# A change to a kernel

A Trainium2 kernel in raw Bass. Each change is traced through the code before it is run; then its result is given, and at the end why.

## The inputs

From the reference program:

~~~python
D_MODEL = 1024
BATCH = 1
SEQ = 256
DEPTH = 1
POOL_WIDTH = 512
POOL_WINDOWS = (2, 4, 8, 16)
POOL_GROUPS = len(POOL_WINDOWS)
POOL_GROUP_WIDTH = POOL_WIDTH // POOL_GROUPS
N_HEADS = 8
HEAD_DIM = 64
ATTN_WIDTH = N_HEADS * HEAD_DIM
N_IDX_HEADS = 4
IDX_DIM = 64
IDX_SCALE = (IDX_DIM ** -0.5) * (N_IDX_HEADS ** -0.5)
ATTN_SCALE = HEAD_DIM ** -0.5
TOPK_MAX = 256
Q_BLOCK = 128
REL_BUCKETS = 32
REL_MAX_DIST = 128
N_BRANCHES = 2
N_EXPERTS = 32
TOP_K_EXPERTS = 4
D_FF = D_MODEL
SWIGLU_LIMIT = 7.0
SWIGLU_ALPHA = 1.702
RMS_EPS = 1e-5
NEG_BIG = -1e30
SPLIT_SIZES = (POOL_WIDTH, ATTN_WIDTH, ATTN_WIDTH, ATTN_WIDTH,
               N_IDX_HEADS * IDX_DIM, IDX_DIM, N_IDX_HEADS, N_BRANCHES * D_MODEL)
D_IN = sum(SPLIT_SIZES)
kernel_name = "hybrid_pool_dsa_gated_moe_block"
_drawn_inputs = setup_inputs
def setup_inputs(seed: int = 0) -> dict:
    key = jax.random.key(seed)
    ks = jax.random.split(key, 20)
    f32 = jnp.float32
    nrm = lambda k, shape, sc: jax.random.normal(k, shape, f32) * sc
    return {
        "x": nrm(ks[0], (BATCH, SEQ, D_MODEL), 1.0),
        "mix_norm": 1.0 + nrm(ks[1], (DEPTH, D_MODEL), 0.02),
        "w_in": nrm(ks[2], (DEPTH, D_MODEL, D_IN), D_MODEL ** -0.5),
        "pool_w": nrm(ks[3], (DEPTH, POOL_GROUPS, POOL_GROUP_WIDTH, POOL_GROUP_WIDTH), POOL_GROUP_WIDTH ** -0.5),
        "pool_scale": 1.0 + nrm(ks[4], (DEPTH, POOL_WIDTH), 0.1),
        "w_branch_pool": nrm(ks[5], (DEPTH, POOL_WIDTH, D_MODEL), POOL_WIDTH ** -0.5),
        "w_branch_attn": nrm(ks[6], (DEPTH, ATTN_WIDTH, D_MODEL), ATTN_WIDTH ** -0.5),
        "rel_bias": nrm(ks[7], (REL_BUCKETS, N_HEADS), 0.5),
        "w_out": nrm(ks[8], (DEPTH, D_MODEL, D_MODEL), D_MODEL ** -0.5),
        "ffn_norm": 1.0 + nrm(ks[9], (DEPTH, D_MODEL), 0.02),
        "w_router": nrm(ks[10], (DEPTH, D_MODEL, N_EXPERTS), D_MODEL ** -0.5),
        "b_router": nrm(ks[11], (DEPTH, N_EXPERTS), 0.01),
        "w1": nrm(ks[12], (DEPTH, N_EXPERTS, D_MODEL, 2 * D_FF), D_MODEL ** -0.5),
        "b1": nrm(ks[13], (DEPTH, N_EXPERTS, 2 * D_FF), 0.01),
        "w2": nrm(ks[14], (DEPTH, N_EXPERTS, D_FF, D_MODEL), D_FF ** -0.5),
        "b2": nrm(ks[15], (DEPTH, N_EXPERTS, D_MODEL), 0.01),
        "final_norm": 1.0 + nrm(ks[16], (D_MODEL,), 0.02),
    }
def setup_inputs(seed=0):
    import zlib
    import numpy as np
    out = dict(_drawn_inputs(seed))
    spreads = {}
    factors = {'b1': 8.0, 'b2': 8.0, 'final_norm': 2.854}
    for name, (base, spread) in spreads.items():
        noise = np.random.default_rng([zlib.crc32(name.encode()), seed]).standard_normal(out[name].shape)
        drawn = base * np.exp(spread * noise) if base else spread * noise
        out[name] = __import__('jax').numpy.asarray(drawn.astype(out[name].dtype))
    for name, factor in factors.items():
        out[name] = (out[name] * factor).astype(out[name].dtype)
    return out
~~~

## The kernel

This version passes the check below. Parts that the changes do not touch are left out, as marked.

~~~python
import concourse.bass as bass
from concourse import mybir
from contextlib import ExitStack
import math
import numpy as np
P = 128
SEQ, D = 256, 1024
TB = SEQ // P
KD = D // P
HALF = 512
POOL_WINDOWS = (2, 4, 8, 16)
NH, DH = 8, 64
NIH, DI = 4, 64
TOPK = SEQ // 4
BUCKETS, MAX_DIST = 32, 128
NE, TOPE = 32, 4
F = D
LIMIT, ALPHA, EPS = 7.0, 1.702, 1e-5
NEG_BIG = -1e30
MASKED, TAKEN = -3.0e38, -3.3e38
SLOTS = 64
# ... lines 22 to 26 left out
SLOT = 2048
FRING = 3
PIECE = SLOT // 2
# ... lines 30 to 33 left out
STEPS = 12
CHUNK = 2 * SLOT
CHUNKS = 6
PLACES = 10
GROUP = 4
GROUPS = NE // GROUP
PAIRS = NE // 2
QUADS = 4
TURNS = GROUP * STEPS // 4 // QUADS
FIRST = 2
K_ID, K_TRI, K_ONE, K_IOTA, K_FOLD, K_BAND = 0, 128, 256, 384, 448, 488
N_CONST = K_BAND + 12 * 128
R_MASK, R_COMB, R_COUNT = 5, 9, 11
def hybrid_block(nc, x, x_cols, w_idx, w_front, pool_w, pool_scale, rel_bias,
# ... lines 48 to 53 left out
    with ctx:
# ... lines 55 to 60 left out
        def at(name, off, n, dt=f32, parts=P):
            assert off + n <= floats, (name, off + n, floats)
            return nc.alloc_sbuf_tensor_at(name, [parts, n], dt, offset=base + 4 * off)[:, :]
# ... lines 64 to 69 left out
        ident, tri = cst[:, K_ID:K_ID + P], cst[:, K_TRI:K_TRI + P]
# ... lines 71 to 74 left out
        ysh = nc.alloc_sbuf_tensor_at("ysh", [P, D], f32r, offset=base + 4 * o_gffn)[:, :].rearrange("p (c n) -> p c n", c=2)
# ... lines 76 to 108 left out
        bg = at("bg", o1 + 2048, HALF, f32r)
        b2s = r1[0:2 * NE, 2560:3072]
        xgT = [r1[:, o:o + 1024].rearrange("p (k s) -> p k s", k=KD) for o in (3072, 4352)]
        gTh = at("gTh", o1 + 4096, SEQ, f32r)
        gTl = at("gTl", o1 + 7296, SEQ, f32r)
        gclip = r1[:, 5376:5888]
        act = r1[:, 5888:6400]
        actT = gclip
        assert o_xs - o_wr >= HALF
        ysl = [at("ysl0", o1 + 6400, HALF, f32r), at("ysl1", o_wr, HALF, f32r)]
# ... lines 119 to 121 left out
        iota_r = r1[:, 7232:7296]
        o_masks = top[0]
# ... lines 124 to 137 left out
        rep8 = rt[:, 176:192].rearrange("p (b e) -> p b e", b=2)
        emask = rt[:, 192:256].rearrange("p (b e) -> p b e", b=2)
        eexp = rt[:, 256:320].rearrange("p (b e) -> p b e", b=2)
        comb = rt[:, 320:386].rearrange("p (b e) -> p b e", b=2)
        posn = rt[:, 386:454].rearrange("p (b e) -> p b e", b=2)
        cmax = rt[0:1, 454:455]
        uclip = rt[:, 464:976]
        b1s = rt[:, 464:1488].rearrange("p (i n) -> p i n", i=2)
        pick = rt[:, 976:1232].rearrange("p (b s) -> p b s", b=TB)
        gpick = rt[:, 1232:1488].rearrange("p (b s) -> p b s", b=TB)
# ... lines 148 to 153 stand in the diff
        o_ring = top[0]
        ring = new("ring", FRING * SLOT).rearrange("p (r n) -> p r n", r=FRING)
        o_early = top[0]
        top[0] += 2 * CHUNK
        o_gates = top[0]
        gates = new("gates", TB * 2 * D).rearrange("p (i b c) -> p i b c", i=2, b=TB)
        skew = at("skew", o_gates, SEQ)[0:NH, :]
        xcm = at("xcm", o_gates + KD * SEQ - KD, KD + KD * SEQ)
        mcol, xc = xcm[:, 0:KD], xcm[:, KD:].rearrange("p (k t) -> p k t", k=KD)
        o_split = top[0]
# ... lines 164 to 171 left out
        bu = new("bu", HALF, f32r)
        bank = [ctx.enter_context(nc.psum_tensor(f"bank{i}", [P, HALF], f32)) for i in range(8)]
        GA, UA, GATHER, YT = bank[0:4]
# ... lines 175 to 178 left out
        chunk_loaded = [sem(f"chunk_loaded{i}") for i in range(PLACES)]
        quad_loaded = [sem(f"quad_loaded{i}") for i in range(QUADS)]
        chunks_used = sem("chunks_used")
# ... lines 182 to 212 left out
        counts_done = sem("counts_done")
        combT_done, combT_ready = sem("combT_done"), sem("combT_ready")
        count_ready = sem("count_ready")
        sel_ready = sem("sel_ready")
        pick_ready, gather_done, xgT_ready = sem("pick_ready"), sem("gather_done"), sem("xgT_ready")
        gpick_ready, gT_done, gT_ready = sem("gpick_ready"), sem("gT_done"), sem("gT_ready")
        gclip_ready, sig_ready, act_ready = sem("gclip_ready"), sem("sig_ready"), sem("act_ready")
        uclip_ready, gu_ready = sem("uclip_ready"), sem("gu_ready")
        actT_done, actT_ready = sem("actT_done"), sem("actT_ready")
        y_high, y_low, scattered = sem("y_high"), sem("y_low"), sem("scattered")
# ... lines 223 to 228 stand in the diff
        out_saved = sem("out_saved")
        END = FIRST * GROUP * CHUNKS
        first = [o_early, o_early + CHUNK, o_masks, o_gates, o_bias, o_bias + CHUNK, o_split, o_split + CHUNK, o_hT, o_xs]
        assert len(first) == PLACES and o_masks + SLOT == o3 and o_xs + SLOT == o1 and o_early == o_bias + 2 * CHUNK
        place = [at(f"place{i}", off, CHUNK) for i, off in enumerate(first)]
        quad = [at(f"quad{i}", o_bias + 2 * i * CHUNK, 2 * CHUNK) for i in range(QUADS)]
        order = [c % PLACES for c in range(END - 2 * QUADS)] + [0, 1, 4, 5, 3, 6, 7, 8]
        plan = []
        for c, i in enumerate(order):
            uses = [n for n in range(c) if order[n] == i]
            plan.append((i, len(uses) + 1, uses[-1] if uses else None))
        halves = plan[END - 2 * QUADS:]
        slots = [(first[halves[2 * n][0]] - o_bias) // (2 * CHUNK) for n in range(QUADS)]
        assert sorted(slots) == list(range(QUADS))
        for n, (i, _, _) in enumerate(halves):
# ... lines 244 to 252 left out
        def _(sp):
            def load(use, src, n):
                if use >= FRING:
                    sp.wait_ge(low_ready, 2 * (use - FRING) + 2)
                sp.dma_start(ring[:, use % FRING, 0:n], src).then_inc(ring_loaded[use % FRING], 16)
            def chunk(e, j, slot, loaded):
                sp.dma_start(slot, w12[e, j // 2, :, (j % 2) * CHUNK:(j % 2 + 1) * CHUNK]).then_inc(loaded, 16)
            for i in range(2):
                part = slice(i * (KD + 4 * SEQ), KD + 4 * (i + 1) * SEQ)
                sp.dma_start(xcm[:, part], x_cols[:, part]).then_inc(xc_loaded[i], 16)
                load(i, w_idx[i, :, :], 4 * N_IDX)
            sp.dma_start(cst, consts[:, 0:K_BAND]).then_inc(cst_loaded, 16)
            sp.dma_start(hot, bucket_hot).then_inc(table_loaded, 16)
            sp.dma_start(table, rel_bias).then_inc(table_loaded, 16)
            for b in range(TB):
                sp.dma_start(xs[:, b, :], x[b * P:(b + 1) * P, :]).then_inc(x_loaded[b], 16)
            for use in range(2, N_PIECES // 2):
                if use == 24:
                    sp.wait_ge(hmax_ready, 2 * NH)
                    sp.wait_ge(piece_used, P_BA)
# ... lines 273 to 286 left out
            for c in range(3, END):
                if c < PLACES:
                    for signal, n in former_use[c - 3]:
                        sp.wait_ge(signal, n)
                else:
                    sp.wait_ge(chunks_used, 2 * plan[c][2] + 2)
                chunk(c // CHUNKS, c % CHUNKS, place[plan[c][0]], chunk_loaded[plan[c][0]])
            def load_group(r, g):
                for c in range(TURNS * QUADS):
                    i = slots[c % QUADS]
                    sp.wait_ge(chunks_used, (r * NE + g * GROUP) * STEPS + 4 * (c - QUADS + 1))
# ... lines 298 to 315 stand in the diff
                with sp.Fori(1, ROUNDS) as r:
                    with sp.Fori(0, GROUPS) as g:
                        load_group(r, g)
            for b, c, ready, n in ((0, 1, out_ready, 1), (1, 1, h_ready, TB + 1),
                                   (1, 0, out_ready, 2), (0, 0, h_ready, TB + 2)):
                half = slice(c * HALF, (c + 1) * HALF)
                sp.wait_ge(ready, n)
                sp.dma_start(out[b * P:(b + 1) * P, half], hs[:, b, half]).then_inc(out_saved, 16)
            sp.wait_ge(out_saved, 16 * 4)
        @block.gpsimd
        def _(pool):
# ... lines 327 to 350 left out
            for n, q in enumerate(ORDER):
# ... lines 352 to 354 left out
                nc.gpsimd.tensor_tensor(m, m, gates[:, 1, q // 2, half], ALU.add).then_inc(merged, 1)
# ... lines 356 to 358 left out
            pool.wait_ge(chunks_used, gain_free)
            pool.dma_start(gfin, final_norm.partition_broadcast(P)).then_inc(gfin_loaded, 16)
        @block.scalar
        def _(a):
            def squares(i, order):
                for n, q in enumerate(order):
# ... lines 365 to 370 left out
                    else:
                        a.wait_ge(scattered, 4 * PAIRS - 3 + n)
# ... lines 373 to 376 left out
            def root(i, b):
                a.wait_ge(var_ready, 2 * i + b + 1)
                nc.scalar.activation(std[:, b:b + 1], var[:, b:b + 1], ACT.Sqrt, scale=1.0 / D).then_inc(std_ready, 1)
            def fetch_root_table():
                nc.scalar.activation(warm[:, 0:1], warm[:, 1:2], ACT.Sqrt)
            def high(n):
# ... lines 383 to 386 left out
                nc.scalar.activation(piece_cols(wh[n % LOOK], n), ring_piece(n), ACT.Copy).then_inc(high_ready, 1)
# ... lines 388 to 393 left out
            def merged_high(banks):
                for j in banks:
                    a.wait_ge(tp_done, j + 1)
                    nc.scalar.activation(hTh[:, 2 * j:2 * j + 2, :],
                                         bank[j][:, :].rearrange("p (k t) -> p k t", k=2), ACT.Copy).then_inc(tp_high, 1)
# ... lines 399 to 403 left out
            def indexer_relu():
                for b in range(TB):
# ... lines 406 to 412 left out
                    for r in range(2):
                        src = bank[4 + 2 * b + r][:, :].rearrange("p (j s) -> p j s", j=2)[:, :, 0:n]
                        nc.scalar.activation(relu[:, r, :, 0:n], src, ACT.Relu,
                                             scale=float(DI ** -0.5 * NIH ** -0.5)).then_inc(relu_ready, 1)
            def group_out(g):
                a.wait_ge(piece_used, P_Q + 4 * (g + 1))
                for b in range(2):
                    src = bank[2 * (g % 2) + b][:, :]
                    pair = src.rearrange("p (b t) -> p b t", b=2)
# ... lines 422 to 427 left out
                    else:
                        if g == 4:
                            a.wait_ge(row_saved, 16)
                        nc.scalar.activation(gates[:, (g - 4) // 2, b, HALF * (g % 2):HALF * (g % 2 + 1)], src, ACT.Copy,
                                             scale=rstd[:, b:b + 1]).then_inc(half_evac, 1)
# ... lines 433 to 438 left out
            def mixed_high():
                a.wait_ge(poolw_loaded, 32)
                for g in range(4):
                    a.wait_ge(pool_done, 2 + g // 2 + 1)
                    nc.scalar.activation(mixh[:, g, :], bank[4 + g // 2][:, (g % 2) * SEQ:(g % 2 + 1) * SEQ], ACT.Copy,
                                         scale=pscale[:, g:g + 1]).then_inc(mix_high, 1)
# ... lines 445 to 453 left out
            def probs_transposed(h):
# ... lines 455 to 457 left out
                nc.scalar.activation(pT[:, h % 2, :], bank[4][:, 0:384], ACT.Copy).then_inc(pT_ready, 1)
            def attended_high(pr):
                a.wait_ge(pv_done, 2 * pr + 2)
                nc.scalar.activation(atth[:, pr, :], bank[5][:, 0:SEQ], ACT.Copy).then_inc(att_high, 1)
# ... lines 462 to 498 left out
            nc.scalar.activation(bg, b1s[:, 0, :], ACT.Copy).then_inc(b1_high, 1)
            nc.scalar.activation(bu, b1s[:, 1, :], ACT.Copy).then_inc(b1_high, 1)
            fetch_root_table()
            squares(1, ORDER)
            for j in (2, 3):
                a.wait_ge(tp_done, 4 + j + 1)
                nc.scalar.activation(xT[:, 2 * j:2 * j + 2, :],
                                     bank[j][:, :].rearrange("p (k t) -> p k t", k=2), ACT.Copy).then_inc(tp_evac, 1)
            for b in range(TB):
                root(1, b)
            a.wait_ge(parts_done, 1)
            nc.scalar.activation(parts, bank[2][:, 0:SEQ], ACT.Copy).then_inc(parts_ready, 1)
            a.wait_ge(nlmax_ready, 1)
            for b in range(TB):
                nc.scalar.activation(eexp[:, b, :], lg[:, b, 0:NE], ACT.Exp, bias=nlmax[:, b:b + 1])\
                    .then_inc(eexp_ready, 1)
            def copy_xgT(halves, h, buffer):
# ... lines 516 to 544 stand in the diff
                nc.scalar.activation(combT[half, :], bank[3][0:NE, 0:SEQ], ACT.Copy).then_inc(combT_ready, 1)
# ... lines 546 to 555 stand in the diff
                    for h in range(2):
                        copy_xgT(r * (2 * PAIRS + 2) + h + 1, h, 0)
                    with a.Fori(0, GROUPS) as g:
                        expert_group(r, g)
                a.wait_ge(scattered, ROUNDS * 4 * PAIRS)
            fetch_root_table()
            squares(2, (0, 2, 1, 3))
            for b in range(TB):
                root(2, b)
            for b, c, n in ((0, 1, 3), (1, 0, 2)):
# ... lines 566 to 568 left out
                nc.scalar.activation(hs[:, b, half], hs[:, b, half], ACT.Copy, scale=rstd[:, b:b + 1])                    .then_inc(out_ready, 1)
        @block.vector
        def _(v):
            def square_sum(i, b, squares_needed):
                v.wait_ge(squares_ready, 4 * i + squares_needed)
                nc.vector.tensor_scalar(var[:, b:b + 1], sq[:, 2 * b:2 * b + 1], sq[:, 2 * b + 1:2 * b + 2], D * EPS,
                                        ALU.add, ALU.add).then_inc(var_ready, 1)
# ... lines 576 to 590 left out
            def keys_indexed():
                v.wait_ge(piece_used, P_Q)
                v.wait_ge(rbc_ready, 1)
                for half in (slice(0, DI), slice(DI, 2 * DI)):
                    nc.vector.tensor_tensor(kiT[half, :], bank[5][0:DI, 0:SEQ], rbc[half, :], ALU.mult).then_inc(kiT_ready, 1)
            def keys_out():
                v.wait_ge(piece_used, P_V)
                for b in range(2):
                    nc.vector.tensor_tensor(kT[:, 2 * b:2 * b + 2, :], bank[2 + b][:, :].rearrange("p (b t) -> p b t", b=2),
                                            rbc.unsqueeze(1).to_broadcast([P, 2, SEQ]), ALU.mult).then_inc(k_evac, 1)
            def merged_low(banks):
                for j in banks:
                    v.wait_ge(tp_high, 4 + j + 1)
                    k = slice(2 * j, 2 * j + 2)
                    nc.vector.tensor_tensor(hTl[:, k, :], bank[j][:, :].rearrange("p (k t) -> p k t", k=2),
                                            hTh[:, k, :].bitcast(f32), ALU.subtract).then_inc(tp_low, 1)
            steps = [0]
            def taking(ins):
                ins.then_inc(taken_ready, 1)
                steps[0] += 1
                v.wait_ge(taken_ready, steps[0])
# ... lines 612 to 626 left out
            def take_quarter(b, last):
# ... lines 628 to 632 left out
                if last:
                    nc.vector.tensor_scalar(keepm[:, b, 0:n], score[:, b, 0:n], (MASKED + TAKEN) / 2, NEG_BIG,
                                            ALU.is_ge, ALU.mult).then_inc(kept_ready, 1)
# ... lines 636 to 740 left out
            nc.vector.tensor_copy(iota_r, iota1).then_inc(iota_ready, 1)
            def make_sel(e):
                for half in (slice(0, SLOTS), slice(SLOTS, 2 * SLOTS)):
                    ins = nc.vector.tensor_copy(sel[half, half], fold[half, bass.ds(e, 1)].to_broadcast([SLOTS, SLOTS]))
                ins.then_inc(sel_ready, 1)
            v.wait_ge(router_loaded, 48)
            nc.vector.tensor_tensor(wr, wr, gcol.unsqueeze(2).to_broadcast([P, KD, NE]), ALU.mult).then_inc(wr_ready, 1)
# ... lines 748 to 755 left out
            for n, q in enumerate(ORDER):
# ... lines 757 to 761 left out
                nc.vector.tensor_tensor(xh, bank[4 + q][:, :], xh, ALU.add).then_inc(x_ready, 1)
# ... lines 763 to 769 left out
            for b in range(TB):
                inverse(1, b)
                nc.vector.scalar_tensor_tensor(out=hs[:, b, :], in0=xs[:, b, :], scalar=rstd[:, b:b + 1],
                                               in1=gffn, op0=ALU.mult, op1=ALU.mult).then_inc(h_ready, 1)
# ... lines 774 to 787 left out
            nc.vector.tensor_scalar(nlmax, top8[:, :, 0], -1.0, None, ALU.mult).then_inc(nlmax_ready, 1)
# ... lines 789 to 800 left out
            link(ins)
            assert routed[0] == R_COMB
            v.wait_ge(rank_done, 1)
            link(nc.vector.scalar_tensor_tensor(out=posn[:, :, 0:NE],
                                                in0=bank[2][:, 0:2 * NE].rearrange("p (b e) -> p b e", b=2),
                                                scalar=1.0, in1=emask, op0=ALU.add, op1=ALU.mult))
            def make_picks(e):
                for b in range(TB):
                    for i in range(2):
# ... lines 810 to 852 stand in the diff
            assert routed[0] == R_COUNT
# ... lines 854 to 860 stand in the diff
                with v.Fori(1, ROUNDS) as r:
                    v.wait_ge(scattered, r * (4 * PAIRS))
                    v.wait_ge(gather_done, r * (2 * PAIRS + 2))
                    nc.vector.tensor_scalar(iota_r, iota_r, float(SLOTS), None, ALU.add).then_inc(iota_ready, 1)
                    v.wait_ge(iota_ready, r + 1)
                    make_picks(0)
                    with v.Fori(0, GROUPS) as g:
                        expert_group(r, g)
                v.wait_ge(scattered, ROUNDS * 4 * PAIRS)
            v.wait_ge(gfin_loaded, 16)
            def scaled(n, q):
                b, half = q // 2, slice(q % 2 * HALF, (q % 2 + 1) * HALF)
                v.wait_ge(squares_ready, 4 * 2 + n + 1)
                nc.vector.tensor_tensor(hs[:, b, half], YSUM[q][:, :], gfin[:, half], ALU.mult).then_inc(scaled_ready, 1)
# ... lines 875 to 881 left out
            nc.vector.scalar_tensor_tensor(out=hs[:, 1, HALF:D], in0=YSUM[3][:, :], scalar=rstd[:, 1:2],
                                           in1=gfin[:, HALF:D], op0=ALU.mult, op1=ALU.mult).then_inc(h_ready, 1)
            v.wait_ge(scaled_ready, 1)
            nc.vector.tensor_scalar(hs[:, 0, 0:HALF], hs[:, 0, 0:HALF], rstd[:, 0:1], None, ALU.mult).then_inc(h_ready, 1)
        @block.tensor
        def _(pe):
            mm = nc.tensor.matmul
# ... lines 889 to 974 left out
            def pooling():
# ... lines 976 to 978 left out
                for g in range(4):
                    ug, bk, c = slice(g * P, (g + 1) * P), bank[4 + g // 2], (g % 2) * SEQ
# ... lines 981 to 1027 left out
            for n in range(N_PIECES):
# ... lines 1029 to 1060 left out
                if n == 1:
                    pe.wait_ge(table_loaded, 32)
                    mm(bank[6][0:NH, 0:SEQ], table, hot, start=True, stop=True).then_inc(skew_done, 1)
# ... lines 1064 to 1073 left out
            lo, hi = slice(0, SLOTS), slice(SLOTS, 2 * SLOTS)
            def bias1(bk, t):
                mm(bk[:, :], sel, t, start=True, stop=False)
# ... lines 1077 to 1089 left out
            pe.wait_ge(sel_ready, 1)
# ... lines 1091 to 1101 left out
            mm(bank[2][:, NE:2 * NE], tri, emask[:, 1, :], start=False, stop=True).then_inc(rank_done, 1)
# ... lines 1103 to 1106 left out
            def gather(h):
                for k in range(4):
                    d = slice((4 * h + k) * P, (4 * h + k + 1) * P)
                    for b in range(TB):
                        ins = mm(GATHER[:, k * P:(k + 1) * P], hs[:, b, d], pick[:, b, :],
                                 start=b == 0, stop=b == TB - 1)
                ins.then_inc(gather_done, 1)
            def loaded_step(r, g, i, j):
                if isinstance(g, int):
                    if g < FIRST:
                        n, loads, _ = plan[(g * GROUP + i) * CHUNKS + j // 2]
                    else:
                        c = i * CHUNKS + j // 2
                        n, loads, _ = halves[c % (2 * QUADS)]
                        loads += 1 + c // (2 * QUADS)
                    if j % 2 == 0:
                        pe.wait_ge(chunk_loaded[n], 16 * loads)
                    return place[n][:, (j % 2) * SLOT:(j % 2 + 1) * SLOT]
                c = (i * STEPS + j) // 4
                if j % 4 == 0:
                    former = FIRST if isinstance(r, int) else FIRST + 1
                    pe.wait_ge(quad_loaded[slots[c % QUADS]], (r * GROUPS + g) * (16 * TURNS) + 16 * (c // QUADS + 1 - former * TURNS))
                return quad[slots[c % QUADS]][:, (j % 4) * SLOT:(j % 4 + 1) * SLOT]
            def scatter(experts):
                pe.wait_ge(y_low, 2 * experts)
                for b in range(TB):
                    t = slice(b * P, (b + 1) * P)
                    for c in range(2):
                        three(YSUM[2 * b + c][:, :], gTh[:, t], gTl[:, t], ysh[:, c, :], ysl[c],
                              False, True).then_inc(scattered, 1)
            def scatter_even(experts):
                pe.wait_ge(y_low, 2 * experts)
                for b in range(TB):
# ... lines 1140 to 1184 stand in the diff
                for k in range(KD):
                    if i % 2 == 0 and k % 4 == 0:
                        if opening and i == 0 and k == 4:
                            gather(1)
                        pe.wait_ge(xgT_ready, r * (2 * PAIRS + 2) + 2 * pair + k // 4 + 1)
                    w = loaded_step(r, g, i, k)
                    for bk, c in ((GA, 0), (UA, F)):
                        for part, c1 in ((lo, c), (hi, c + HALF)):
                            ins = mm(bk[part, :], xgT[i // 2 % 2][:, k, own], w[:, c1:c1 + HALF],
                                     start=False, stop=k == KD - 1)
                    ins.then_inc(chunks_used, 1)
                if opening:
                    if i == 0:
                        pe.wait_ge(combT_ready, 2)
                        pe.wait_ge(b2_loaded, 16)
                    rows = slice((i % 2) * NE, (i % 2 + 1) * NE)
                    mm(YSUM[i][:, :], combT[rows, (i // 2) * P:(i // 2 + 1) * P], b2s[rows, :],
                       start=False, stop=True, skip_group_check=True)
                if late and i % 2 == 0 and not (opening and i == 0):
                    scatter(u)
                if i % 2 == 0:
                    pe.wait_ge(gpick_ready, r * PAIRS + pair + 1)
# ... lines 1207 to 1216 stand in the diff
                gather(i % 2)
                pe.wait_ge(act_ready, u + 1)
                for c in range(4):
                    ins = nc.tensor.transpose(GA[:, c * P:(c + 1) * P], act[:, c * P:(c + 1) * P], ident)
                ins.then_inc(actT_done, 1)
                pe.wait_ge(sel_ready, u + 2)
                bias1(UA, bu)
                if i % 2 == 0:
# ... lines 1225 to 1232 stand in the diff
                    for kk in range(2):
                        k = 2 * (j - KD) + kk
                        a_k = actT[:, (k % 4) * P + (k // 4) * SLOTS:(k % 4) * P + (k // 4 + 1) * SLOTS]
                        for part, c1 in ((lo, 0), (hi, HALF)):
                            ins = mm(YT[part, :], a_k, w[:, kk, c1:c1 + HALF], start=k == 0, stop=k == KD - 1)
                    ins.then_inc(chunks_used, 1)
                bias1(GA, bg)
                if i % 2 and not late:
                    scatter(u + 1)
            pe.wait_ge(pick_ready, 1)
            gather(0)
            pe.wait_ge(routing, R_COUNT)
            for b in range(TB):
                ins = nc.tensor.transpose(bank[3][0:NE, b * P:(b + 1) * P], comb[:, b, 0:NE], ident)
            ins.then_inc(combT_done, 1)
            for e in range(FIRST * GROUP):
                expert(0, e // GROUP, e % GROUP)
# ... lines 1250 to 1261 stand in the diff
                bias1(UA, bu)
                bias1(GA, bg)
                with pe.Fori(1, ROUNDS) as r:
                    pe.wait_ge(pick_ready, r * (PAIRS + 1) + 1)
                    for h in range(2):
                        pe.wait_ge(xgT_ready, r * (2 * PAIRS + 2) + h)
                        gather(h)
                    with pe.Fori(0, GROUPS) as g:
                        for i in range(GROUP):
                            expert(r, g, i)
def constants():
# ... lines 1273 to 1280 left out
    for g, w in enumerate(POOL_WINDOWS):
# ... lines 1282 to 1285 left out
        for i, m in enumerate(blocks):
            at = K_BAND + (3 * g + i) * P
# ... lines 1288 to 1327 left out
~~~

## The check

Each version is built for the chip and then run in the instruction-level simulator with its race detector on. The run must end, and the outputs must be finite and agree with the reference within bounds. A version can fail by a data race, a semaphore race, a deadlock, NaN or inf, wrong values, a read of memory that it has not written, or a refusal by the build. The simulator fills memory that was never written with NaN and refuses most reads of bytes that still belong to an earlier tile.

## Change 1, to the kernel above

~~~diff
--- before.py
+++ after.py
@@ -148,6 +148,7 @@
         count = at("count", o3 + 2048 + 456, 1, i32, 1)
         gT2 = at("gT2", o_masks + D, SEQ)
         yl = [at(f"yl{c}", o_masks + D + SEQ + c * HALF, HALF) for c in range(2)]
+        actT_even = at("actT_even", o_masks + D + SEQ + 2 * HALF, HALF)
         junk = at("junk", o_xs, TB * D).rearrange("p (b d) -> p b d", b=TB)
         o_bias = top[0]
         bias = new("bias", NH * SEQ).rearrange("p (h s) -> p h s", h=NH)
@@ -223,6 +224,7 @@
         gT_low = sem("gT_low")
         b1_high, b1_split = sem("b1_high"), sem("b1_split")
         tail_loaded = [sem(f"tail_loaded{i}") for i in range(2)]
+        last_used = (NE - 2) * STEPS
         gT2_done, gT2_ready, out_ready = sem("gT2_done"), sem("gT2_ready"), sem("out_ready")
         scaled_ready = sem("scaled_ready")
         iota_ready = sem("iota_ready")
@@ -298,18 +300,20 @@
                     sp.dma_start(quad[i], w12[g * GROUP + c // 3, c % 3, :, :]).then_inc(quad_loaded[i], 16)
             with sp.Fori(FIRST, GROUPS - 1) as g:
                 load_group(0, g)
-            for c in range(GROUP * CHUNKS):
-                e, j, i = NE - GROUP + c // CHUNKS, c % CHUNKS, halves[c % (2 * QUADS)][0]
+            last_order = [(NE - 4, range(CHUNKS)), (NE - 3, range(CHUNKS)), (NE - 2, range(4)), (NE - 1, range(4)),
+                          (NE - 2, range(4, CHUNKS)), (NE - 1, range(4, CHUNKS))]
+            for c, (e, j) in enumerate((e, j) for e, js in last_order for j in js):
+                i = halves[c % (2 * QUADS)][0]
                 former = 2 * (c - 2 * QUADS + 1) if c >= 2 * QUADS else 4 * (c // 2 - QUADS + 1)
                 sp.wait_ge(chunks_used, (NE - GROUP) * STEPS + former)
-                if e < NE - 1 or j < CHUNKS - 3:
+                if (e, j) == (NE - 1, CHUNKS - 2):
+                    sp.dma_start(place[i], w2_last[0, :, :]).then_inc(chunk_loaded[i], 16)
+                elif (e, j) == (NE - 1, CHUNKS - 1):
+                    for lo_col, hi_col, loaded in ((0, SLOT, chunk_loaded[i]), (SLOT, SLOT + PIECE, tail_loaded[0]),
+                                                   (SLOT + PIECE, CHUNK, tail_loaded[1])):
+                        sp.dma_start(place[i][:, lo_col:hi_col], w2_last[1, :, lo_col:hi_col]).then_inc(loaded, 16)
+                else:
                     chunk(e, j, place[i], chunk_loaded[i])
-                elif j == CHUNKS - 2:
-                    sp.dma_start(place[i], w2_last[0, :, :]).then_inc(chunk_loaded[i], 16)
-                else:
-                    src, loaded = (w12[e, j // 2, :, CHUNK:], tail_loaded[0]) if j == CHUNKS - 3 else (w2_last[1, :, :], tail_loaded[1])
-                    sp.dma_start(place[i][:, 0:SLOT], src[:, 0:SLOT]).then_inc(chunk_loaded[i], 16)
-                    sp.dma_start(place[i][:, SLOT:CHUNK], src[:, SLOT:CHUNK]).then_inc(loaded, 16)
             sp.wait_ge(count_ready, 1)
             most = sp.value_load(count[0:1, 0:1], min_val=0, max_val=SEQ)
             with sp.If(most > SLOTS):
@@ -516,29 +520,40 @@
                 a.wait_ge(gather_done, halves)
                 nc.scalar.activation(xgT[buffer][:, 4 * h:4 * h + 4, :],
                                      GATHER[:, :].rearrange("p (k s) -> p k s", k=4), ACT.Copy).then_inc(xgT_ready, 1)
-            def expert_group(r, g, final=False):
-                for i in range(GROUP):
+            def sigmoid(u):
+                a.wait_ge(gclip_ready, u + 1)
+                nc.scalar.activation(act, gclip, ACT.Sigmoid, scale=ALPHA).then_inc(sig_ready, 1)
+            def gates_transposed(pair):
+                a.wait_ge(gT_done, pair + 1)
+                nc.scalar.activation(gTh, YT[:, 0:SEQ], ACT.Copy).then_inc(gT_ready, 1)
+            def act_transposed(u, t, bk):
+                a.wait_ge(actT_done, u + 1)
+                nc.scalar.activation(t, bk[:, :], ACT.Copy).then_inc(actT_ready, 1)
+            def sums_high(steps, own):
+                a.wait_ge(chunks_used, steps)
+                for c in range(2):
+                    nc.scalar.activation(ysh[own, c, :], YT[c * SLOTS:(c + 1) * SLOTS, :], ACT.Copy)\
+                        .then_inc(y_high, 1)
+            def expert_group(r, g, experts=GROUP):
+                for i in range(experts):
                     u = r * NE + g * GROUP + i
-                    a.wait_ge(gclip_ready, u + 1)
-                    nc.scalar.activation(act, gclip, ACT.Sigmoid, scale=ALPHA).then_inc(sig_ready, 1)
-                    if final and i == GROUP - 2:
-                        a.wait_ge(gT2_done, 1)
-                        nc.scalar.activation(gT2[0:SLOTS, :], YT[0:SLOTS, SEQ:2 * SEQ], ACT.Copy).then_inc(gT2_ready, 1)
-                        nc.scalar.activation(gT2[SLOTS:P, :], YT[SLOTS:P, 0:SEQ], ACT.Copy).then_inc(gT2_ready, 1)
+                    sigmoid(u)
                     if i % 2 == 0:
-                        a.wait_ge(gT_done, r * PAIRS + g * (GROUP // 2) + i // 2 + 1)
-                        nc.scalar.activation(gTh, YT[:, 0:SEQ], ACT.Copy).then_inc(gT_ready, 1)
-                    if not (final and i == GROUP - 1):
-                        copy_xgT(r * (2 * PAIRS + 2) + g * GROUP + i + 3, i % 2, (i // 2 + 1) % 2)
-                    a.wait_ge(actT_done, u + 1)
-                    nc.scalar.activation(actT, GA[:, :], ACT.Copy).then_inc(actT_ready, 1)
-                    if final and i == GROUP - 1:
-                        break
-                    a.wait_ge(chunks_used, u * STEPS + STEPS)
-                    own = slice((i % 2) * SLOTS, (i % 2 + 1) * SLOTS)
-                    for c in range(2):
-                        nc.scalar.activation(ysh[own, c, :], YT[c * SLOTS:(c + 1) * SLOTS, :], ACT.Copy)\
-                            .then_inc(y_high, 1)
+                        gates_transposed(r * PAIRS + g * (GROUP // 2) + i // 2)
+                    copy_xgT(r * (2 * PAIRS + 2) + g * GROUP + i + 3, i % 2, (i // 2 + 1) % 2)
+                    act_transposed(u, actT, GA)
+                    sums_high(u * STEPS + STEPS, slice((i % 2) * SLOTS, (i % 2 + 1) * SLOTS))
+            def last_pair():
+                u = NE - 2
+                sigmoid(u)
+                a.wait_ge(gT2_done, 1)
+                nc.scalar.activation(gT2[0:SLOTS, :], YT[0:SLOTS, SEQ:2 * SEQ], ACT.Copy).then_inc(gT2_ready, 1)
+                nc.scalar.activation(gT2[SLOTS:P, :], YT[SLOTS:P, 0:SEQ], ACT.Copy).then_inc(gT2_ready, 1)
+                gates_transposed(PAIRS - 1)
+                act_transposed(u, actT_even, GATHER)
+                sigmoid(u + 1)
+                sums_high(last_used + KD + STEPS, slice(0, SLOTS))
+                act_transposed(u + 1, actT, GA)
             copy_xgT(1, 0, 0)
             a.wait_ge(combT_done, 1)
             for half in (slice(0, NE), slice(NE, 2 * NE)):
@@ -546,10 +561,12 @@
             copy_xgT(2, 1, 0)
             with a.Fori(0, GROUPS - 1) as g:
                 expert_group(0, g)
-            expert_group(0, GROUPS - 1, final=True)
+            expert_group(0, GROUPS - 1, GROUP - 2)
+            last_pair()
             a.wait_ge(count_ready, 1)
             most = a.value_load(count[0:1, 0:1], min_val=0, max_val=SEQ)
             with a.If(most > SLOTS):
+                copy_xgT(2 * PAIRS + 1, 0, 0)
                 copy_xgT(2 * PAIRS + 2, 1, 0)
                 nc.scalar.activation(junk[:, 0, 0:1], warm[:, 1:2], ACT.Copy).then_inc(y_high, 2)
                 with a.Fori(1, ROUNDS) as r:
@@ -810,43 +827,55 @@
                         ins = nc.vector.tensor_scalar(pick[:, b, i * SLOTS:(i + 1) * SLOTS], iota_r,
                                                       posn[:, b, bass.ds(e + i, 1)], None, ALU.is_equal)
                 ins.then_inc(pick_ready, 1)
-            def expert_group(r, g, final=False):
-                for i in range(GROUP):
+            def gate_picks(r, e):
+                v.wait_ge(gather_done, r * (2 * PAIRS + 2) + e + 2)
+                for b in range(TB):
+                    for j in range(2):
+                        ins = nc.vector.tensor_scalar(gpick[:, b, j * SLOTS:(j + 1) * SLOTS], iota_r,
+                                                      posn[:, b, bass.ds(e + j, 1)],
+                                                      comb[:, b, bass.ds(e + j, 1)],
+                                                      ALU.is_equal, ALU.mult)
+                ins.then_inc(gpick_ready, 1)
+                make_picks(e + 2)
+            def activated(u, steps, e):
+                v.wait_ge(chunks_used, steps)
+                nc.vector.tensor_scalar(gclip, GA[:, :], LIMIT, None, ALU.min).then_inc(gclip_ready, 1)
+                nc.vector.tensor_scalar(uclip, UA[:, :], LIMIT, -LIMIT, ALU.min, ALU.max).then_inc(uclip_ready, 1)
+                v.wait_ge(uclip_ready, u + 1)
+                nc.vector.scalar_tensor_tensor(out=uclip, in0=uclip, scalar=1.0, in1=gclip,
+                                               op0=ALU.add, op1=ALU.mult).then_inc(gu_ready, 1)
+                v.wait_ge(sig_ready, u + 1)
+                v.wait_ge(gu_ready, u + 1)
+                nc.vector.tensor_tensor(act, uclip, act, ALU.mult).then_inc(act_ready, 1)
+                make_sel(e + 1)
+            def gates_low(pair):
+                v.wait_ge(gT_ready, pair + 1)
+                nc.vector.tensor_tensor(gTl, YT[:, 0:SEQ], gTh.bitcast(f32), ALU.subtract).then_inc(gT_low, 1)
+            def sums_low(u, own):
+                for c in range(2):
+                    v.wait_ge(y_high, 2 * u + c + 1)
+                    nc.vector.tensor_tensor(ysl[c][own, :], YT[c * SLOTS:(c + 1) * SLOTS, :],
+                                            ysh[own, c, :].bitcast(f32), ALU.subtract).then_inc(y_low, 1)
+            def expert_group(r, g, experts=GROUP):
+                for i in range(experts):
                     e = g * GROUP + i
                     u = r * NE + e
                     if i % 2 == 0:
-                        v.wait_ge(gather_done, r * (2 * PAIRS + 2) + e + 2)
-                        for b in range(TB):
-                            for j in range(2):
-                                ins = nc.vector.tensor_scalar(gpick[:, b, j * SLOTS:(j + 1) * SLOTS], iota_r,
-                                                              posn[:, b, bass.ds(e + j, 1)],
-                                                              comb[:, b, bass.ds(e + j, 1)],
-                                                              ALU.is_equal, ALU.mult)
-                        ins.then_inc(gpick_ready, 1)
-                        make_picks(e + 2)
-                    v.wait_ge(chunks_used, u * STEPS + KD)
-                    nc.vector.tensor_scalar(gclip, GA[:, :], LIMIT, None, ALU.min).then_inc(gclip_ready, 1)
-                    nc.vector.tensor_scalar(uclip, UA[:, :], LIMIT, -LIMIT, ALU.min, ALU.max).then_inc(uclip_ready, 1)
-                    v.wait_ge(uclip_ready, u + 1)
-                    nc.vector.scalar_tensor_tensor(out=uclip, in0=uclip, scalar=1.0, in1=gclip,
-                                                   op0=ALU.add, op1=ALU.mult).then_inc(gu_ready, 1)
-                    v.wait_ge(sig_ready, u + 1)
-                    v.wait_ge(gu_ready, u + 1)
-                    nc.vector.tensor_tensor(act, uclip, act, ALU.mult).then_inc(act_ready, 1)
-                    make_sel(e + 1)
+                        gate_picks(r, e)
+                    activated(u, u * STEPS + KD, e)
                     if i % 2 == 0:
-                        v.wait_ge(gT_ready, r * PAIRS + g * (GROUP // 2) + i // 2 + 1)
-                        nc.vector.tensor_tensor(gTl, YT[:, 0:SEQ], gTh.bitcast(f32), ALU.subtract).then_inc(gT_low, 1)
-                    if final and i == GROUP - 1:
-                        for c, bk in enumerate((UA, YT)):
-                            v.wait_ge(chunks_used, u * STEPS + KD + 2 * (c + 1))
-                            nc.vector.tensor_copy(yl[c], bk[:, :]).then_inc(y_low, 1)
-                        break
-                    own = slice((i % 2) * SLOTS, (i % 2 + 1) * SLOTS)
-                    for c in range(2):
-                        v.wait_ge(y_high, 2 * u + c + 1)
-                        nc.vector.tensor_tensor(ysl[c][own, :], YT[c * SLOTS:(c + 1) * SLOTS, :],
-                                                ysh[own, c, :].bitcast(f32), ALU.subtract).then_inc(y_low, 1)
+                        gates_low(r * PAIRS + g * (GROUP // 2) + i // 2)
+                    sums_low(u, slice((i % 2) * SLOTS, (i % 2 + 1) * SLOTS))
+            def last_pair():
+                u = NE - 2
+                gate_picks(0, u)
+                activated(u, last_used + KD, u)
+                gates_low(PAIRS - 1)
+                activated(u + 1, last_used + 2 * KD, u + 1)
+                sums_low(u, slice(0, SLOTS))
+                for c, bk in enumerate((UA, GATHER)):
+                    v.wait_ge(chunks_used, last_used + KD + STEPS + 2 * (c + 1))
+                    nc.vector.tensor_copy(yl[c], bk[:, :]).then_inc(y_low, 1)
             make_picks(0)
             v.wait_ge(counts_done, 1)
             link(nc.vector.tensor_reduce(cmax, bank[3][0:1, 0:NE], X, ALU.max))
@@ -854,7 +883,8 @@
             nc.vector.tensor_copy(count, cmax).then_inc(count_ready, 1)
             with v.Fori(0, GROUPS - 1) as g:
                 expert_group(0, g)
-            expert_group(0, GROUPS - 1, final=True)
+            expert_group(0, GROUPS - 1, GROUP - 2)
+            last_pair()
             v.wait_ge(count_ready, 1)
             most = v.value_load(count[0:1, 0:1], min_val=0, max_val=SEQ)
             with v.If(most > SLOTS):
@@ -1140,45 +1170,80 @@
                     t = slice(b * P, (b + 1) * P)
                     for c in range(2):
                         three(YSUM[2 * b + c][:, :], gTh[lo, t], gTl[lo, t], ysh[lo, c, :], ysl[c][lo, :], False, True)
-            def last_expert():
-                u = NE - 1
-                for k in range(KD):
-                    w = loaded_step(0, GROUPS - 1, GROUP - 1, k)
-                    if k == KD - 1:
-                        pe.wait_ge(tail_loaded[0], 16)
-                    for bk, c in ((GA, 0), (UA, F)):
-                        for part, c1 in ((lo, c), (hi, c + HALF)):
-                            ins = mm(bk[part, :], xgT[(GROUP - 1) // 2 % 2][:, k, hi], w[:, c1:c1 + HALF],
-                                     start=False, stop=k == KD - 1)
-                    ins.then_inc(chunks_used, 1)
-                scatter_even(u)
+            def last_chunk(c):
+                n, loads, _ = halves[c % (2 * QUADS)]
+                pe.wait_ge(chunk_loaded[n], 16 * (loads + 1 + c // (2 * QUADS)))
+                return place[n]
+            def transposed_act(bk):
+                for c in range(4):
+                    ins = nc.tensor.transpose(bk[:, c * P:(c + 1) * P], act[:, c * P:(c + 1) * P], ident)
+                ins.then_inc(actT_done, 1)
+            def columns_of(t, k):
+                return t[:, (k % 4) * P + (k // 4) * SLOTS:(k % 4) * P + (k // 4 + 1) * SLOTS]
+            def last_pair():
+                u, c0 = NE - 2, (GROUP - 2) * CHUNKS
+                def first_matrix(own, c0):
+                    for k in range(KD):
+                        if k % 2 == 0:
+                            t = last_chunk(c0 + k // 2)
+                        w = t[:, (k % 2) * SLOT:(k % 2 + 1) * SLOT]
+                        for bk, c in ((GA, 0), (UA, F)):
+                            for part, c1 in ((lo, c), (hi, c + HALF)):
+                                ins = mm(bk[part, :], xgT[1][:, k, own], w[:, c1:c1 + HALF], start=False, stop=k == KD - 1)
+                        ins.then_inc(chunks_used, 1)
+                pe.wait_ge(xgT_ready, 2 * PAIRS)
+                first_matrix(lo, c0)
+                scatter(u)
+                pe.wait_ge(gpick_ready, PAIRS)
+                for b in range(TB):
+                    ins = nc.tensor.transpose(YT[:, b * P:(b + 1) * P], gpick[:, b, :], ident)
+                ins.then_inc(gT_done, 1)
+                for b in range(TB):
+                    ins = nc.tensor.transpose(YT[lo, SEQ + b * P:SEQ + (b + 1) * P], gpick[:, b, hi], ident)
+                ins.then_inc(gT2_done, 1)
+                pe.wait_ge(uclip_ready, u + 1)
                 pe.wait_ge(act_ready, u + 1)
-                for c in range(4):
-                    ins = nc.tensor.transpose(GA[:, c * P:(c + 1) * P], act[:, c * P:(c + 1) * P], ident)
-                ins.then_inc(actT_done, 1)
+                transposed_act(GATHER)
+                pe.wait_ge(sel_ready, u + 2)
+                bias1(UA, bu)
+                bias1(GA, bg)
+                first_matrix(hi, c0 + 4)
+                pe.wait_ge(gT_low, PAIRS)
+                pe.wait_ge(gT2_ready, 2)
                 pe.wait_ge(actT_ready, u + 1)
-                for c, bk in enumerate((UA, YT)):
-                    for k in range(0, KD, 2):
-                        if k % 4 == 0:
-                            w = loaded_step(0, GROUPS - 1, GROUP - 1, KD + 2 * c + k // 4).rearrange("p (k n) -> p k n", k=4)
-                        if c and k == KD // 2:
-                            pe.wait_ge(tail_loaded[1], 16)
-                        for part, kk in ((lo, k), (hi, k + 1)):
-                            a_k = actT[:, (kk % 4) * P + (kk // 4) * SLOTS:(kk % 4) * P + (kk // 4 + 1) * SLOTS]
-                            ins = mm(bk[part, :], a_k, w[:, kk % 4, :], start=k == 0, stop=k == KD - 2)
-                        if k % 4:
+                for c in range(2):
+                    w = last_chunk(c0 + 8 + c).rearrange("p (k n) -> p k n", k=4)
+                    for kk in range(4):
+                        k = 4 * c + kk
+                        for part, c1 in ((lo, 0), (hi, HALF)):
+                            ins = mm(YT[part, :], columns_of(actT_even, k), w[:, kk, c1:c1 + HALF], start=k == 0, stop=k == KD - 1)
+                        if kk % 2:
                             ins.then_inc(chunks_used, 1)
-                pe.wait_ge(gT2_ready, 2)
-                for c in range(2):
-                    pe.wait_ge(y_low, 2 * u + c + 1)
+                pe.wait_ge(act_ready, u + 2)
+                transposed_act(GA)
+                scatter_even(u + 1)
+                pe.wait_ge(actT_ready, u + 2)
+                def scatter_last(c):
+                    pe.wait_ge(y_low, 2 * (u + 1) + c + 1)
                     for b in range(TB):
                         mm(YSUM[2 * b + c][:, :], gT2[:, b * P:(b + 1) * P], yl[c], start=False, stop=True,
                            skip_group_check=True).then_inc(scattered, 1)
+                for c, bk in enumerate((UA, GATHER)):
+                    w = last_chunk(c0 + 10 + c).rearrange("p (k n) -> p k n", k=KD)
+                    for k in range(0, KD, 2):
+                        if c and k == KD // 2:
+                            scatter_last(0)
+                        if c and k >= KD // 2:
+                            pe.wait_ge(tail_loaded[(k - KD // 2) // 2], 16)
+                        for part, kk in ((lo, k), (hi, k + 1)):
+                            ins = mm(bk[part, :], columns_of(actT, kk), w[:, kk, :], start=k == 0, stop=k == KD - 2)
+                        if k % 4:
+                            ins.then_inc(chunks_used, 1)
+                scatter_last(1)
             def expert(r, g, i):
                 e = g * GROUP + i
                 u = r * NE + e
                 opening = isinstance(g, int) and g == 0
-                final = isinstance(g, int) and g == GROUPS - 1
                 late = isinstance(r, int)
                 pair = g * (GROUP // 2) + i // 2
                 own = slice((i % 2) * SLOTS, (i % 2 + 1) * SLOTS)
@@ -1207,10 +1272,6 @@
                     for b in range(TB):
                         ins = nc.tensor.transpose(YT[:, b * P:(b + 1) * P], gpick[:, b, :], ident)
                     ins.then_inc(gT_done, 1)
-                    if final and i == GROUP - 2:
-                        for b in range(TB):
-                            ins = nc.tensor.transpose(YT[lo, SEQ + b * P:SEQ + (b + 1) * P], gpick[:, b, hi], ident)
-                        ins.then_inc(gT2_done, 1)
                     pe.wait_ge(pick_ready, r * (PAIRS + 1) + pair + 2)
                 else:
                     pe.wait_ge(xgT_ready, r * (2 * PAIRS + 2) + 2 * pair + 3)
@@ -1225,8 +1286,6 @@
                     pe.wait_ge(gT_low, r * PAIRS + pair + 1)
                 else:
                     pe.wait_ge(y_low, 2 * u)
-                if final and i == GROUP - 2:
-                    pe.wait_ge(gT2_ready, 2)
                 pe.wait_ge(actT_ready, u + 1)
                 for j in range(KD, STEPS):
                     w = loaded_step(r, g, i, j).rearrange("p (k n) -> p k n", k=2)
@@ -1250,12 +1309,14 @@
             with pe.Fori(FIRST, GROUPS - 1) as g:
                 for i in range(GROUP):
                     expert(0, g, i)
-            for i in range(GROUP - 1):
+            for i in range(GROUP - 2):
                 expert(0, GROUPS - 1, i)
-            last_expert()
+            last_pair()
             pe.wait_ge(count_ready, 1)
             most = pe.value_load(count[0:1, 0:1], min_val=0, max_val=SEQ)
             with pe.If(most > SLOTS):
+                pe.wait_ge(pick_ready, PAIRS + 1)
+                gather(0)
                 pe.wait_ge(xgT_ready, 2 * PAIRS + 1)
                 gather(1)
                 pe.wait_ge(sel_ready, NE + 1)
~~~

### Trace

1. The diff, in order.
- `actT_even`: 512 f32 at `o_masks + 2304`. `last_used` = 30*12 = 360.
- SP: the last group's 24 chunks are reordered, and `w2_last[1]` is split in three over one `chunk_loaded` and both `tail_loaded`.
- ScalarE: helpers, a `last_pair`, and an extra `copy_xgT(33, 0, 0)` in the If.
- VectorE: helpers and a `last_pair`; `yl[1]` now reads GATHER.
- TensorE: `last_pair` replaces experts 30 and 31; `gather(0)` moves into the If; the `final` parts go.

2. Space for `actT_even`. `gT2` covers 1024..1280 past `o_masks`, `yl` covers 1280..2304, `actT_even` 2304..2816. The assertion puts `o3` at `o_masks + 2048`, so all lie in place 2, which runs to 4096. Is place 2 live here? The first 40 chunks use `c % 10`, so chunk 32 (expert 5) is its last use; the final order `[0, 1, 4, 5, 3, 6, 7, 8]` omits it, and quads start at `o_bias`. `count` lies at 4552, beyond. The lines placing `gfin` are left out; no printed line puts it here. ScalarE writes all 128x512 before TensorE's `actT_ready` wait of 31. The operand is f32 like the weight places.

3. Chunk order. 6+6+4+4+2+2 = 24. Expert 30's first matrix is chunks 12..15, expert 31's 16..19, expert 30's second 20 and 21, expert 31's second 22 and 23. TensorE asks for `c0 + k // 2` with c0 = 12, then 16, `c0+8+c`, `c0+10+c`: these match. The load wait for chunk 12 is 336+10 = 346, chunk 4's end; for chunk 23 it is 368, chunk 15's end. Each chunk still takes two increments, so reuse is safe.

4. Load counts. `16 * (loads + 1 + c // 8)` matches `loaded_step`. Chunk 23 adds 16 to its `chunk_loaded` for columns 0:2048 (k 0..3), then `tail_loaded[0]` for 2048:3072 (k 4, 5) and `[1]` for 3072:4096 (k 6, 7). TensorE waits `tail_loaded[(k-4)//2]` at k = 4 and 6. Each semaphore has one DMA, so no intermediate count can satisfy the wait of 16.

5. `chunks_used`: 360, then 368 (even first), 376 (odd first), 380 (even second, kk = 1 and 3 twice), 382 (UA, k = 2 and 6), 384 (GATHER). VectorE waits 368, 376, 382, 384; ScalarE waits 380. All agree. In a later round the quad loads wait 372, 376, 380, 384, the ends of chunks 17, 19, 21, 23.

6. Entry to the pair. The gathers count 2 + 30 = 32, and TensorE waits `xgT_ready` 32; pair 15 is in `xgT[1]`, its upper half written by expert 29's copy with buffer 1. VectorE's `gate_picks(0, 30)` waits `gather_done` 32 before overwriting `pick` and `gpick`; the former gpick transposes precede those gathers in issue order, and the Trainium skill's tensor page states matmuls complete in program order.

7. GATHER as the transposed activation's bank. Could ScalarE still be reading gathered x? `xgT_ready` 32 closes it. Later the odd result overwrites GATHER only after `actT_ready` 32, which follows the `actT_even` copy on ScalarE.

8. GA and UA reuse. `bias1(UA, bu)` and `bias1(GA, bg)` come after `act_ready` 31. VectorE produced that after both clips, and `act` waited for `gu_ready` and `sig_ready`. `sel_ready` 32 is make_sel(31), the right bias row. make_sel(32) comes after `chunks_used` 376, after those bias reads.

9. The gclip/actT alias. VectorE writes `gclip` for expert 31 at 376 while expert 30's second matrix may still be unissued. Does that destroy its activations? That matrix reads `columns_of(actT_even, k)`, so the overlap is harmless. `sigmoid(31)` overwrites `act` only after ScalarE waited `actT_done` 31. The final write into `actT` waits `actT_done` 32, after VectorE finished with gclip.

10. YT. Gate transposes come after scatter(30), which waited `y_low` 60, so expert 29's sums were read. ScalarE reads after `gT2_done`, then makes `gTh`; VectorE reads after `gT_ready` 16. TensorE overwrites YT after `gT_low` 16 and `gT2_ready` 2. The two gate readers of one bank are therefore ordered. For the sums, VectorE reads partitions 0..63 while ScalarE may read 64..127: different quadrants, which the Trainium skill's PSUM page measures as clean.

11. Deadlock walk. TensorE stops for `act_ready` 32; VectorE needs `sig_ready` 32; ScalarE reaches `sigmoid(31)` before its wait for 380, having only needed `actT_done` 31. `scatter_even(31)` needs `y_low` 62: ScalarE's `y_high` 61 and 62 need 380, already issued; VectorE's `activated(31)` is finished. ScalarE then takes `actT_done` 32, issued before `scatter_even`. At GATHER k = 4, `scatter_last(0)` needs `y_low` 63, which VectorE gives at 382, already reached. `scatter_last(1)` needs 64, given at 384. Nothing circles.

12. Numbers. `three` in `scatter_even` uses `lo` rows, expert 30 only. `gT2` holds expert 31's gates on both halves: rows 0:64 from the extra transpose, 64:128 from the hi rows of the full one. `yl[c]` holds even-k sums below and odd-k sums above, so K = 128 adds both. Each of UA and GATHER clears with start at k = 0 in both halves. Intervening scatter matmuls are in YSUM banks, so they clear no bits of GATHER. Even's w view has four rows of 1024 and `k = 4c + kk`, the same data as the former two-row steps.

13. Ends. `scattered` is 60 after scatter(30), then 61 (YSUM 0), 62 (YSUM 2), 63, 64, matching `squares(2, (0, 2, 1, 3))`. In the If, `pick_ready` 17 precedes `gather(0)`; GATHER's last reader gave `y_low` 64. Copies 33 and 34 match the two gathers, and `y_high` 62 + 2 = 64. `sel_ready` is 33, as waited. The removed late gather was needed only there.

14. Forecast. The riskiest new access is the early clip into `gclip` while expert 30's second matrix is pending; `actT_even` closes it, with GATHER guarded by `xgT_ready` 32. The left-out place of `gfin` is the remaining uncertainty. No fault was found; a pass is expected.

Verdict before the run: it passes the check (chance of passing: 88 in 100).

### Result

The version passed the check. It also gave the right result on a Trainium2 chip.

## Why change 1 passed

A near version failed with a data race:

~~~text
PsumBankConflict: PSUM bank conflict (core 0): Activation READ(bank3) and the earlier PE WRITE(bank3) both use PSUM bank 3, partitions 0-31, and nothing orders them: the earlier instruction is PE instruction #3010 and engine Activation is only synchronized with PE instructions through #3008.
Prior Instruction I-4762 :  PE Matmult out=[dt.float32@bank3_set+384:[[512, 64], [1, 128]]] in=[dt.float32@cst_50_set:[[488, 128], [1, 128]], dt.float32@r3_73_set+3472:[[3584, 128], [1, 64]]] start_tensor_calc=True stop_tensor_calc=True is_transpose=True tile_size=(128, 64) tile_position=(0, 0)  update:S[gT2_done]++1
[cut]
~~~

From that version to this one:

~~~diff
--- before.py
+++ after.py
@@ -547,8 +547,8 @@
                 u = NE - 2
                 sigmoid(u)
-                gates_transposed(PAIRS - 1)
                 a.wait_ge(gT2_done, 1)
                 nc.scalar.activation(gT2[0:SLOTS, :], YT[0:SLOTS, SEQ:2 * SEQ], ACT.Copy).then_inc(gT2_ready, 1)
                 nc.scalar.activation(gT2[SLOTS:P, :], YT[SLOTS:P, 0:SEQ], ACT.Copy).then_inc(gT2_ready, 1)
+                gates_transposed(PAIRS - 1)
                 act_transposed(u, actT_even, GATHER)
                 sigmoid(u + 1)
~~~

The place most likely to break is YT (bank 3) in `last_pair`. TensorE issues two groups of transposes into it: `YT[:, b * P:(b + 1) * P]` with `gT_done`, then `YT[lo, SEQ + b * P:SEQ + (b + 1) * P]` with `gT2_done`. No TensorE wait stands between them. A ScalarE read released by `gT_done` alone can meet the second group's writes in partitions 0-31.

Here ScalarE runs `a.wait_ge(gT2_done, 1)` before its first YT read, and `gates_transposed(PAIRS - 1)` comes after both `gT2` copies. Matmuls complete in program order (the Trainium skill's tensor page), so the later signal covers all four transposes.

The near version called `gates_transposed` first. Its message names an Activation read of bank3 against PE instruction #3010, a transpose at `bank3_set+384` that updates `gT2_done`, with Activation synchronized only through #3008. Columns 384 to 511 are the b = 1 half; #3008 fits the `gT_done` transpose, two instructions earlier. The read covers columns 0:256, so bytes do not overlap.

The deciding rule, from the message and the skill's PSUM page, is that two engines on one bank and 32-partition quadrant need an order. The old kernel had the same protection: its `final` branch waited for `gT2_done` before the `gT_done` copy.

The trace in hindsight. The forecast was right. Step 10 treats the deciding place but only thinly: "ScalarE reads after `gT2_done`, then makes `gTh`" is true and is the order that matters, yet the hazard of the second transposes against a read released by `gT_done` is never named. Step 14 puts the main risk at `gclip`, which `actT_even` closes.

Recounting gives 24 chunks, `chunks_used` 360, 368, 376, 380, 382, 384, `gT_low` 16, `y_low` 60 to 64 and `scattered` 60 to 64, as written. Steps 2 and 14 leave the place of `gfin` open because its lines are left out; the pass settles that for the simulator, and the chip run gave the right result. Whether the rounds inside the If ran is not shown.

To carry over. When ScalarE reads a PSUM bank into which TensorE issues two signalled groups back to back, and the later group writes a 32-partition quadrant that the read touches, check that the first read waits for the later group's signal, even if the columns read belong to the first group.
